# A change to a kernel

A Trainium2 kernel in raw Bass. Each change is traced through the code before it is run; then its result is given, and at the end why.

## The inputs

From the reference program:

~~~python
D_MODEL = 2048
BATCH = 1
SEQ = 512
DEPTH = 1
CTX_LEN = 256
GRID_W = 64
N_DIR = 2
D_MIX = D_MODEL
SSD_WIDTH = D_MIX // 2
GDN_WIDTH = D_MIX - SSD_WIDTH
SSD_HEAD_DIM = 64
SSD_HEADS = SSD_WIDTH // SSD_HEAD_DIM
SSD_GROUPS = 2
SSD_HEADS_PER_GROUP = SSD_HEADS // SSD_GROUPS
SSD_STATE = 128
SSD_CONV_DIM = SSD_WIDTH + 2 * SSD_GROUPS * SSD_STATE
GDN_HEAD_DIM = 128
GDN_HEADS = GDN_WIDTH // GDN_HEAD_DIM
GDN_CONV_DIM = 3 * GDN_WIDTH
CONV_K = 5
CHUNK = 128
EPS = 1e-6
OFF_XBC = D_MIX
OFF_DT = OFF_XBC + SSD_CONV_DIM
OFF_QKV = OFF_DT + N_DIR * SSD_HEADS
OFF_BETA = OFF_QKV + GDN_CONV_DIM
OFF_ALPHA = OFF_BETA + N_DIR * GDN_HEADS
IN_DIM = OFF_ALPHA + N_DIR * GDN_HEADS
DEPTH_2 = 2
N_MEM = 256
W_MEM = D_MODEL // 4
W_CONV = (D_MODEL - W_MEM) // 2
W_DIFF = D_MODEL - W_MEM - W_CONV
W_MIX = W_CONV + W_DIFF + W_MEM
CONV_GROUP_DIM = 128
CONV_GROUPS = W_CONV // CONV_GROUP_DIM
CONV_WIDTH = 3
DIFF_V_DIM = 128
DIFF_HALF_DIM = 64
MEM_HEAD_DIM = 128
def setup_inputs(seed=0):
    out = dict(first_inputs(seed))
    for name, value in second_inputs(seed + 1).items():
        if name != "x":
            out[name + "_2"] = value
    return out
def setup_inputs(seed=0):
    import zlib
    import numpy as np
    out = dict(_drawn_inputs(seed))
    spreads = {}
    factors = {'c_ctx': 3.634,
     'b_ada': 3.205,
     'conv_ssd_b': 5.177,
     'ssd_d': 3.224,
     'ssd_norm_w': 2.763,
     'gdn_norm_w': 4.775,
     'conv_b_2': 6.095,
     'diff_q_norm_g_2': 7.679,
     'diff_k_norm_g_2': 8.0,
     'lambda_k2_2': 5.373,
     'diff_head_norm_g_2': 7.5,
     'mem_norm_g_2': 8.0,
     'mem_q_norm_g_2': 8.0,
     'mem_k_norm_g_2': 8.0}
    for name, (base, spread) in spreads.items():
        noise = np.random.default_rng([zlib.crc32(name.encode()), seed]).standard_normal(out[name].shape)
        drawn = base * np.exp(spread * noise) if base else spread * noise
        out[name] = jnp.asarray(drawn.astype(out[name].dtype))
    for name, factor in factors.items():
        out[name] = (out[name] * factor).astype(out[name].dtype)
    return out
~~~

## The kernel

This version passes the check below. Parts that the changes do not touch are left out, as marked.

~~~python
import numpy as np
import concourse.bass as bass
from concourse import mybir
from contextlib import ExitStack
F32 = mybir.dt.float32
F32R = mybir.dt.float32r
BF16 = mybir.dt.bfloat16
ACT = mybir.ActivationFunctionType
ALU = mybir.AluOpType
AX = mybir.AxisListType
P = 128
D = 2048
KT = D // P
LAT, CTX = 512, 256
TOK = LAT + CTX
EPS = 1e-6
GRID = 64
TAPS = 5
SSD_W, SSD_H, SSD_P, SSD_N, SSD_G = 1024, 16, 64, 128, 2
GDN_W, GDN_H = 1024, 8
XBC = SSD_W + 2 * SSD_G * SSD_N
# ... lines 22 to 25 left out
NSMALL = 2 * SSD_H + 4 * GDN_H
LCH, CCH = LAT // P, CTX // P
NCH = LCH + CCH
# ... lines 29 to 31 left out
LAYERS = 2
W_CONV, W_DIFF, W_MEM = 768, 768, 512
IN2 = 4 * W_CONV + 4 * W_DIFF + 2 * W_MEM
MEMTOK = 256
DH, MH = W_DIFF // P, W_MEM // P
# ... lines 37 to 43 left out
def constants():
# ... lines 45 to 68 left out
    bias = (-slopes[None, :, None] * dist[:, None, :]).astype(np.float32)
# ... lines 70 to 77 left out
COL = {}
# ... lines 79 to 81 left out
        COL[_name] = _t * P + _at
        _at += _n
NMOD = 2 * KT
COL["mod"] = len(ROWS) * P
NCOL = COL["mod"] + 2 * NMOD
class Phase:
# ... lines 88 to 97 left out
    def sb(self, name, shape, dt=F32, side=None):
        return self.ctx.enter_context(self.nc.sbuf_tensor(f"{self.name}_{name}", shape, dt, side=side))
    def pb(self, name, n=512):
        return self.ctx.enter_context(self.nc.psum_tensor(f"{self.name}_{name}", [P, n], F32))
    def sem(self, name):
        self.sems.append(self.nc.alloc_semaphore(f"{self.name}_{name}"))
        return self.sems[-1]
def bc(ap, n, at):
    v = ap.unsqueeze(at)
    shape = list(v.shape)
    shape[at] = n
    return v.to_broadcast(shape)
def front_inputs(inp):
# ... lines 111 to 114 left out
    for rows in ROWS:
        for name, n in rows:
# ... lines 117 to 119 left out
            params[:, COL[name]:COL[name] + n] = v.reshape(n, P).T
    cT = np.concatenate([inp["c"].reshape(KT, P), inp["c_ctx"].reshape(KT, P)]).T
    return {
        "w_ada": blocks(inp["w_ada"][0], 3 * D // 512),
        "w_kv": np.concatenate([blocks(w, 2 * W_MEM // 512) for w in inp["w_mem_kv_2"]]),
        "xT": np.concatenate([inp["x"][0], inp["ctx"][0]]).T,
        "memT": inp["mem_2"][0].T,
# ... lines 127 to 154 stand in the diff
        cact = ph.sb("cact", [P, 2 * KT])
        c_wide = ph.sb("c_wide", [P, KT, P // GROUPS])
        sel = ph.sb("sel", [P, 2])
        rows = ph.sb("rows", [P, 2, 512])
        memT, msq, xsq = ph.sb("memT", [P, KT, MEMTOK]), ph.sb("msq", [P, 2, 4, MEMTOK]), ph.sb("xsq", [P, XBUF, TOK])
        u_hi, u_lo = ph.sb("u_hi", [P, KT, MEMTOK], F32R), ph.sb("u_lo", [P, KT, MEMTOK], F32R)
        mrs, ones = ph.sb("mrs", [P, MEMTOK]), ph.sb("ones", [P, P])
        acc, pst, kvb = ([ph.pb(f"{n}{j}") for j in range(2)] for n in ("acc", "pst", "kvb"))
# ... lines 163 to 176 stand in the diff
        def strip(kt):
            n = P // GROUPS
            return slice(kt % GROUPS * n, (kt % GROUPS + 1) * n)
        with nc.Block() as block:
            @block.sync
            def _(sp):
                def store_kv(r):
                    for j in range(2):
                        sp.wait_ge(kv_taken, 2 * r + j + 1)
                        row = r % 2 * 512 + j * 256
# ... lines 187 to 207 stand in the diff
                    if i - DEEP in kv_at and kv_at[i - DEEP] < NK - 1:
                        store_kv(kv_at[i - DEEP])
                for i, (t, h) in enumerate(unit_order()[:W_DEEP]):
                    sp.dma_start(unit_stage[:, i, :, :].rearrange("p k n -> p (k n)"), dr.in_units[t, h]).then_inc(unit_loaded[i], 16)
                for r in range(NK):
                    if r not in [q for i, q in kv_at.items() if i + DEEP < NU and q < NK - 1]:
                        store_kv(r)
            @block.tensor
            def _(pe):
                pe.wait_ge(c_placed, 1)
                def turn_rows(b):
                    pe.wait_ge(row_ready, b + 1)
                    pe.wait_ge(sel_ready, 1)
                    for m in range(4):
# ... lines 222 to 228 stand in the diff
                        pe.wait_ge(w_loaded[i % DEEP], 16 * (i // DEEP + 1))
                        for k in range(UK):
                            kt = 2 * u + k
                            mm = pe.matmul(acc[b % 2][strip(kt), :], c_wide[:, kt, :], stage[:, i % DEEP, k, :],
# ... lines 233 to 242 stand in the diff
                            for m in range(4):
                                for n, (w, ut) in enumerate(((whi, u_hi), (whi, u_lo), (wlo, u_hi))):
                                    mm = pe.matmul(kvb[m // 2][:, m % 2 * 256:(m % 2 + 1) * 256], w[:, split_no[i] % SLOTS, k, m * P:(m + 1) * P], ut[:, kt, :],
                                                   start=(kt == n == 0 and m % 2 == 0), stop=(kt == KT - 1 and n == 2), skip_group_check=True)
                    mm.then_inc(unit_done, 1)
                    if i in rows_at:
                        turn_rows(rows_at[i])
                    if i in msq_at:
                        q = msq_at[i]
                        if q == 0:
                            pe.wait_ge(ones_loaded, 32)
                        pe.wait_ge(m_squared, q + 1)
                        for k in range(4):
                            mm = pe.matmul(mst[:, 0:MEMTOK], ones[:], msq[:, q % 2, k, :], start=(q == k == 0), stop=(q == k == 3))
                        mm.then_inc(m_summed, 1)
                    if i == XVAR_AT - 1:
# ... lines 259 to 267 stand in the diff
                act.activation(cact[:], cact[:], ACT.Silu).then_inc(act_done, 1)
                act.wait_ge(act_done, 1)
                act.wait_ge(c_zeroed, 1)
# ... lines 271 to 284 stand in the diff
                    if kind == "k":
# ... lines 286 to 295 stand in the diff
                        if k >= XBUF:
                            act.wait_ge(x_added, k - XBUF + 2)
                        act.activation(xsq[:, k % XBUF, :], x_sb[:, k, :], ACT.Square).then_inc(x_squared, 1)
# ... lines 299 to 333 stand in the diff
                        j = split_no[i]
                        dve.wait_ge(hi_ready, j + 1)
                        for k in range(UK):
# ... lines 337 to 342 stand in the diff
                        if k:
                            dve.tensor_tensor(xsq[:, k % XBUF, :], xsq[:, k % XBUF, :], xsq[:, (k - 1) % XBUF, :], ALU.add)
                        dve.drain().then_inc(x_added, 1)
                    if i == XVAR_AT:
                        dve.wait_ge(x_summed, 1)
# ... lines 348 to 356 stand in the diff
                        dve.tensor_tensor(x_sb[:, k, :], x_sb[:, k, :], rs[:], ALU.mult)
                    if i in take_at:
# ... lines 359 to 374 stand in the diff
W_UK = 4
W_U = KT // W_UK
W_DEEP, W_LEAD = 5, 3
# ... lines 378 to 385 left out
    for t, (kind, n) in enumerate(W_TILES):
# ... lines 387 to 401 left out
class Handover:
    def __init__(self, ph, room):
        self.ph = ph
# ... lines 405 to 407 left out
        self.c_loaded, self.eps_ready = ph.sem("c_loaded"), ph.sem("eps_ready")
# ... lines 409 to 421 left out
def gdn_rows(src, i, at):
    return src[at + i * GDN_GW:at + (i + 1) * GDN_GW, :].rearrange("(k p) t -> p k t", p=P)
# ... lines 424 to 430 stand in the diff
    tile_no = {tile: t for t, tile in enumerate(W_TILES)}
    LEAD = W_LEAD
    seq = unit_order()
    NU = len(seq)
    last = [seq.index((t, W_U - 1)) for t in range(len(W_TILES))]
# ... lines 436 to 439 left out
        return LAT if W_TILES[t][0] in ("q", "z") else TOK
# ... lines 441 to 491 left out
    assert max(gate_at) + 3 < early_square and EARLY0 + 22 < NU
    with Phase(nc, "proj") as ph:
# ... lines 494 to 500 stand in the diff
        bias, rate = ph.sb("bias", [NSMALL, 2]), ph.sb("rate", [NSMALL, 1])
        gacc = ph.sb("gacc", [P, 512])
# ... lines 503 to 522 left out
        def banks(t):
            if t == LEAD - 1:
                return s1, s2
            n = (t + 1) % 2 if t < LEAD else t % 2
            return lat[n], ctx[n]
# ... lines 528 to 534 stand in the diff
        dec_d, dec_a, dec_p, dec_done, arow_stored = (ph.sem(n) for n in ("dec_d", "dec_a", "dec_p", "dec_done", "arow_stored"))
        turned, taken, cb_done, cb_taken = ph.sem("turned"), ph.sem("taken"), ph.sem("cb_done"), ph.sem("cb_taken")
# ... lines 537 to 560 left out
        def conv_cols(t, tap):
            kind, n = W_TILES[t]
            if kind in ("x", "B", "C"):
                ch = {"x": 0, "B": 8, "C": 10}[kind] + n
                w0, b0 = COL["conv_ssd_w"] + tap * (XBC // P) + ch, COL["conv_ssd_b"] + ch
                return cols[:, w0:w0 + 1], cols[:, b0:b0 + 1]
            w0 = COL["conv_gdn_w"] + tap * (3 * GDN_W // P) + {"q": 0, "k": 8, "v": 16}[kind] + n
# ... lines 568 to 586 left out
        with nc.Block() as block:
            @block.sync
            def _(sp):
# ... lines 590 to 600 left out
                def load_gate(j):
                    if j == 0:
                        for n in range(2):
                            sp.wait_ge(kv_stored[n], 16 * LAYERS * 2 * W_MEM // 512)
# ... lines 605 to 607 left out
                    sp.dma_start(wg[:, j % 2, :], dr.w_ada[2 * D // 512 + q, kt // 2, :, kt % 2 * 512:(kt % 2 + 1) * 512]).then_inc(g_loaded[j % 2], 16)
                def load_early():
                    def const(t, at, n):
                        sp.dma_start(t, dr.consts[:, at:at + n]).then_inc(early.c_loaded, 16)
# ... lines 612 to 626 left out
                for i in range(NU + TAIL):
                    if DEEP <= i < NU:
                        sp.wait_ge(lo_ready, i - DEEP + 1)
                        sp.dma_start(stage[:, i % DEEP, :, :].rearrange("p k n -> p (k n)"), dr.in_units[seq[i][0], seq[i][1]])\
                            .then_inc(w_loaded[i % DEEP], 16)
# ... lines 632 to 718 left out
            def _(pe):
                def start_unit(i):
                    t, hu = seq[i]
                    if hu == 0 and t >= LEAD:
                        before = user_before(t)
                        if is_conv(before):
                            pe.wait_ge(taps_done, conv_no[before] + 1)
                        else:
                            pe.wait_ge(evacuated, before + 1)
                    pe.wait_ge(lo_ready, i + 1)
                def products(i, k):
                    t, hu = seq[i]
                    kt = hu * UK + k
                    if t < LEAD:
                        pe.wait_ge(u_left, kt + 1)
# ... lines 734 to 781 left out
                def sum_squares(n):
                    if n == 0:
                        pe.wait_ge(c_loaded, 48)
                    pe.wait_ge(squared, n + 1)
                    pe.matmul(s1[:], ones[:], tmp[:, n % 2, :], start=(n % 4 == 0), stop=(n % 4 == 3)).then_inc(summed, 1)
                def decay(i):
                    if i == 17:
                        pe.wait_ge(dec_d, 3)
                        pe.wait_ge(taps_done, conv_no[LEAD - 1] + 1)
# ... lines 791 to 805 left out
                def early_sums():
                    pe.wait_ge(early.c_loaded, 64)
# ... lines 808 to 813 left out
                def between(i):
# ... lines 815 to 823 left out
                    if i in cb_at:
# ... lines 825 to 834 stand in the diff
                for i in range(LEAD, NU):
# ... lines 836 to 838 left out
                    mm.then_inc(unit_done, 1)
                    between(i)
            @block.scalar
            def _(act):
                def split(i):
                    act.wait_ge(w_loaded[i % DEEP], 16 * (i // DEEP + 1))
                    if i >= SLOTS:
# ... lines 846 to 858 stand in the diff
                    act.wait_ge(unit_done, last[t] + 1)
                    lat_t, ctx_t = banks(t)
                    if kind == "s":
                        act.wait_ge(u_left, KT)
                        act.activation(raw[:, 0:LAT], lat_t[0:NSMALL, :], ACT.Copy)
                        act.activation(raw[:, LAT:TOK], ctx_t[0:NSMALL, 0:CTX], ACT.Copy)
# ... lines 865 to 879 left out
                def decay(i):
                    if i == 15:
# ... lines 882 to 886 left out
                        act.activation(ab, ab, ACT.Exp, scale=-1.0).then_inc(dec_a, 1)
                    if i == 17:
# ... lines 889 to 891 left out
                        act.activation(sg, lnu, ACT.Exp, scale=-1.0).then_inc(dec_a, 1)
# ... lines 893 to 898 left out
                def exponential(n):
                    act.wait_ge(e_masked, n + 1)
                    for d in range(2):
                        for c in range(LCH):
                            op = act.activation(E[:, n % 2, d, c, :], E[:, n % 2, d, c, :], ACT.Exp,
                                                bias=tq[:, Q_NA, c, n + d * SSD_H:n + d * SSD_H + 1])
                    op.then_inc(e_ready, 1)
                def early_parts(i):
                    if i == early_square:
                        act.wait_ge(early.kc_loaded, 16)
                        act.wait_ge(g_summed, D // 512)
                        act.activation(csq, early.kT[:, :, LAT:TOK], ACT.Square).then_inc(early.kc_squared, 1)
# ... lines 911 to 914 left out
                    if i == early_log:
                        act.wait_ge(early.eps_ready, 1)
                        act.wait_ge(cs_done, 1)
                        for c, bank in enumerate((s1, s2)):
                            act.activation(csq[:, 2 * c:2 * c + 2, :], bank[:].rearrange("p (h t) -> p h t", h=2), ACT.Ln, bias=early.eps[:, 1:2])
                    if i == early_root:
                        act.drain()
                        act.activation(csq, csq, ACT.Exp, scale=-0.5).then_inc(early.kc_root, 1)
                    if i in early_decay_lat:
                        d, half = early_decay_lat[i]
# ... lines 925 to 937 stand in the diff
                        if k < KT:
                            move_u(k)
                        if k <= KT:
                            round_u(k - 1)
                for i in range(LEAD * W_U, NU + TAIL):
                    if i < NU:
                        split(i)
# ... lines 945 to 953 left out
                    if i in sum_at:
# ... lines 955 to 958 left out
                        act.activation(tmp[:, n % 2, :], zt[:, n % 4, :], ACT.Square).then_inc(squared, 1)
                    if i - 1 in norm_at:
                        act.wait_ge(var_ready, norm_at[i - 1] + 1)
                        act.activation(rsg, rsg, ACT.Sqrt).then_inc(root_ready, 1)
                    early_parts(i)
            @block.vector
            def _(dve):
                def split(i):
# ... lines 967 to 969 left out
                def left_u(k):
                    dve.wait_ge(u_rounded, k + 1)
                    dve.tensor_tensor(u_lo[:, k, :], x[:, k, :], u_hi[:, k, :].bitcast(F32), ALU.subtract).then_inc(u_left, 1)
# ... lines 973 to 987 left out
                def decay(i):
                    if i == 14:
                        dve.wait_ge(evacuated, 1)
                        dve.wait_ge(b_loaded, 64)
                        dve.tensor_scalar(xs, raw, bias[:, 0:1], None, ALU.add).then_inc(dec_d, 1)
# ... lines 993 to 1040 left out
                def take(e):
                    kind, n, part = e
                    dve.wait_ge(turned, turn_no[e] + 1)
                    if kind == "y":
                        dve.wait_ge(evacuated, tile_no["z", n] + 1)
                        dve.tensor_tensor(zt[:, n % 4, :], tb[:], zt[:, n % 4, :], ALU.mult).then_inc(taken, 1)
                        return
                    c0, nch = (0, LCH) if part == 0 else (LCH, CCH)
                    dst = b_tok[:, c0:c0 + nch, :] if kind == "b" else x_tok[:, c0:c0 + nch, n % 4 * P:(n % 4 + 1) * P]
                    dve.tensor_copy(dst, tb[:, 0:nch * P].rearrange("p (c e) -> p c e", c=nch)).then_inc(taken, 1)
                def step(s):
                    g, t, d = s
                    c, r0 = SCAN[d][t], d * SSD_H + g * HG
                    if s in off_no:
# ... lines 1055 to 1058 left out
                        dve.tensor_tensor(by_head(tmp[:, n % 2, :]), by_head(s2[:]), heads(tq[:, Q_EA, c, r0:r0 + HG]), ALU.mult).then_inc(tmp_ready, 1)
# ... lines 1060 to 1097 left out
                def early_shift(n, chunks, loaded, shifted):
                    d, h = divmod(n, GDN_HG)
                    if n == 0:
                        dve.wait_ge(loaded, 32)
                        dve.wait_ge(early.c_loaded, 64)
# ... lines 1103 to 1114 left out
                        dve.wait_ge(early.kc_root, 1)
                        dve.tensor_tensor(early.kT[:, :, LAT:TOK], early.kT[:, :, LAT:TOK], csq, ALU.mult).then_inc(early.kc_unit, 1)
# ... lines 1117 to 1127 stand in the diff
                split(2)
                for i in range(LEAD, LEAD * W_U):
                    split(i)
# ... lines 1131 to 1133 left out
                for i in range(LEAD * W_U, NU + TAIL):
                    if i < NU:
                        split(i)
# ... lines 1137 to 1153 left out
                    if i in norm_at:
                        dve.wait_ge(summed, 4 * norm_at[i] + 4)
                        dve.tensor_scalar(rsg, s1[:], 1.0 / GW, EPS, ALU.mult, ALU.add).then_inc(var_ready, 1)
# ... lines 1157 to 1166 left out
def gdn(nc, dr, cols, tq, ident, pre):
    HG, GW, LV = GDN_HG, GDN_GW, GDN_LV
# ... lines 1169 to 1172 left out
    SLOTS = range(1, LV)
# ... lines 1174 to 1217 left out
    with Phase(nc, "gdn") as ph:
# ... lines 1219 to 1230 left out
        r, vn, vp, S, Sd = (ph.sb(n, [P, 2, GW]) for n in ("r", "vn", "vp", "S", "Sd"))
# ... lines 1232 to 1236 left out
        c_loaded, eps_ready, tt_zeroed = pre.c_loaded, pre.eps_ready, ph.sem("tt_zeroed")
# ... lines 1238 to 1279 left out
        with nc.Block() as block:
# ... lines 1281 to 1522 left out
            def _(act):
                act.wait_ge(eps_ready, 1)
                def take(e):
                    i, kind, c = e
                    if kind in ON_DVE:
                        return
                    bank = Y[item_no[e] % 2]
                    act.wait_ge(item_done, item_no[e] + 1)
                    if kind in ("v", "k"):
                        if i and c < LCH:
                            for d in range(2):
                                act.wait_ge(r_ready[d], i * NCH)
                                act.wait_ge(ds_done[d], i * (NCH - 1))
                        op = act.activation(item_target(e), bank[:], ACT.Copy)
                    if kind in ("kk", "kq"):
                        if i:
                            for d in range(2):
                                if kind == "kq":
                                    act.wait_ge(attn_ready[d], LCH * i)
                                else:
                                    act.wait_ge(at_ready[d], NCH * (i - 1) + CCH if c >= LCH else NCH * i)
                        op = act.activation(item_target(e), bank[:], ACT.Copy)
                    if kind == "cs":
                        op = act.activation(sk[:, 2 * c:2 * c + 2, 0:CTX], bank[:].rearrange("p (h t) -> p h t", h=2), ACT.Ln, bias=eps[:, 1:2])
                    if kind == "ks":
                        op = act.activation(sk[:, c, :], bank[:], ACT.Ln, bias=eps[:, 1:2])
                    if kind == "qs":
                        op = act.activation(sq[:, c, :], bank[:], ACT.Ln, bias=eps[:, 0:1], scale=float(P))
                    if kind == "lu":
                        for d in range(2):
                            op = act.activation(per_head(TT[early(d), d, i % 2, :])[:, :, late(d)], per_head(bank[early(d), 0:BW]), ACT.Copy)
                    op.then_inc(item_a, 1)
# ... lines 1555 to 1697 left out
            def _(dve):
                dve.wait_ge(c_loaded, 64)
                def take(e):
                    i, kind, c = e
                    if kind not in ON_DVE:
                        return
                    bank = Y[item_no[e] % 2]
                    dve.wait_ge(item_done, item_no[e] + 1)
                    if kind == "lg":
                        dve.tensor_scalar(QL[:], bank[:, 0:BW], -1.0, None, ALU.mult).then_inc(item_d, 1)
                        return
                    if kind == "o":
                        if c == 0:
                            dve.wait_ge(z_loaded, 16 * (i + 1))
                        dve.scalar_tensor_tensor(out=zT[:, c, :], in0=bank[:], scalar=cols[:, COL["gdn_norm_w"]:COL["gdn_norm_w"] + 1],
                                                 in1=zT[:, c, :], op0=ALU.mult, op1=ALU.mult).then_inc(item_d, 1)
                        return
# ... lines 1715 to 1882 left out
CT = W_CONV // P
# ... lines 1884 to 1900 left out
NU = len(UNITS)
U_OUT = 2 * N_IN
UK = KT // 2
# ... lines 1904 to 1930 left out
def layers(nc, dr, cols, c_lat, ident, rs, x, x_rs):
# ... lines 1932 to 1938 left out
    DEEP, SLOTS, LEAD = 4, 4, 3
# ... lines 1940 to 1949 left out
        for t, (kind, _) in enumerate(TILES):
# ... lines 1951 to 1957 left out
        at = [(7, "mk", 0), (11, "mk", 1)]
# ... lines 1959 to 1964 left out
        for beat, kind, n in sorted(at):
# ... lines 1966 to 1975 left out
        at = [(7, "mv", 0), (8, "mv", 1)]
# ... lines 1977 to 1980 left out
        for beat, kind, n in sorted(at):
# ... lines 1982 to 1991 left out
    with Phase(nc, "lay") as ph:
        stage = ph.sb("stage", [P, DEEP, UK, P])
        whi, wlo = ph.sb("whi", [P, SLOTS, UK, P], F32R), ph.sb("wlo", [P, SLOTS, UK, P], F32R)
        u_hi, u_lo = ph.sb("u_hi", [P, KT, LAT], F32R), ph.sb("u_lo", [P, KT, LAT], F32R)
# ... lines 1996 to 1998 left out
        sc = x[:, DH + MH:KT, :]
# ... lines 2000 to 2026 left out
        w_loaded = [ph.sem(f"w_loaded{j}") for j in range(DEEP)]
        hi_ready, lo_ready, unit_done = ph.sem("hi_ready"), ph.sem("lo_ready"), ph.sem("unit_done")
        u_made, u_rounded, u_left = (ph.sem(n) for n in ("u_made", "u_rounded", "u_left"))
        c_loaded, lam_loaded, mk_loaded, mv_loaded = (ph.sem(n) for n in ("c_loaded", "lam_loaded", "mk_loaded", "mv_loaded"))
# ... lines 2031 to 2062 left out
        with nc.Block() as block:
# ... lines 2064 to 2193 left out
                def start_unit(i):
                    l, j = divmod(i, NU)
                    t, h = UNITS[j]
                    if h == 0:
                        first_use(l, t)
                    pe.wait_ge(lo_ready, NX + i + 1)
# ... lines 2200 to 2360 left out
            def _(act):
                def split(i):
# ... lines 2363 to 2418 left out
                def invert(e):
                    l, kind, n = norms[e]
                    scale, at = eps_of[kind]
# ... lines 2422 to 2428 left out
                def take(e):
                    l, kind, n = turns[e]
                    act.wait_ge(turned, e + 1)
                    if kind == "mv":
                        act.wait_ge(mpv_done, 2 * MH * l)
                        dst = mv_tok[:, n, :]
                    if kind == "v":
                        act.wait_ge(pv_done, LCH * (l * DH + n))
                        dst = four[:, 3, :]
                    if kind == "p":
                        blk = l * DH * LCH + n
                        if blk >= 2:
                            act.wait_ge(pv_done, blk - 1)
                        dst = PT[:, blk % 2].rearrange("p k q -> p (k q)")
                    if kind == "m":
                        act.wait_ge(mpv_done, 2 * (l * MH + n // 2))
                        dst = mPT[:, n % 2, :]
                    act.activation(dst, tb[:], ACT.Copy).then_inc(taken, 1)
# ... lines 2447 to 2554 left out
            def _(dve):
                def split(i):
# ... lines 2557 to 2563 left out
                def make_gamma():
                    dve.wait_ge(g_turned, 1)
                    b0, w0 = COL["b_ada"] + 2 * KT, COL["post_norm_w"]
# ... lines 2567 to 2606 left out
                def evacuate(l, t):
# ... lines 2608 to 2628 left out
                    if kind == "x":
# ... lines 2630 to 2632 left out
                        w0, b0 = COL["conv_w_2"] + 3 * l * CT + n, COL["conv_b_2"] + l * CT + n
# ... lines 2634 to 2661 left out
                def scale(e):
# ... lines 2663 to 2768 left out
                for i in range(NQ_ALL + 1):
# ... lines 2770 to 2795 left out
                    if i == 5:
# ... lines 2797 to 2800 left out
                        dve.tensor_reduce(lam[:], lamp[:].rearrange("p n (l e) -> p (n l) e", l=LAYERS), AX.X, ALU.add).then_inc(lam_sum, 1)
# ... lines 2802 to 2821 left out
def program(nc, dr):
    with Phase(nc, "all") as whole:
        cols = whole.sb("cols", [P, NCOL])
        ident = whole.sb("ident", [P, P])
        rs = whole.sb("rs", [P, TOK])
        c_lat = whole.sb("c_lat", [P, KT])
        with Phase(nc, "mixers") as ph:
            tq = ph.sb("tq", [P, NQ, NCH, NSMALL])
            x_sb = ph.sb("x_sb", [P, KT, TOK])
            early = Handover(ph, x_sb[:].rearrange("p k t -> p (k t)"))
# ... lines 2832 to 2841 stand in the diff
            layers(nc, dr, cols, c_lat, ident, rs, x, x_rs)
def kernel(**inputs):
# ... lines 2844 to 2847 left out
    arrays, dr = {}, {}
    laid_out = {name: inputs[name] for name in INPUTS} | front_inputs(inputs)
    for name, a in laid_out.items():
        a = np.ascontiguousarray(a)
        arrays[f"in_{name}_dram"] = a
        dr[name] = nc.dram_tensor(f"in_{name}_dram", a.shape, mybir.dt.from_np(a.dtype), kind="ExternalInput").ap()
# ... lines 2854 to 2856 left out
        dr[name] = nc.dram_tensor(f"{name}_dram", a.shape, F32, kind="ExternalInput").ap()
    for name, shape in SCRATCH.items():
        dr[name] = nc.dram_tensor(f"scr_{name}", shape, F32, kind="Internal").ap()
# ... lines 2860 to 2863 left out
~~~

## The check

Each version is built for the chip and then run in the instruction-level simulator with its race detector on. The run must end, and the outputs must be finite and agree with the reference within bounds. A version can fail by a data race, a semaphore race, a deadlock, NaN or inf, wrong values, a read of memory that it has not written, or a refusal by the build. The simulator fills memory that was never written with NaN and refuses most reads of bytes that still belong to an earlier tile. The race detector takes semaphore waits and drains, with what follows from them, as order. Queue order serves between TensorE's matmuls and transposes, except in the row-tile case below; on another engine it does not order a compute instruction's write after an earlier compute instruction's read, whatever the distance. It also counts as data races, when nothing orders them, two engines on one PSUM bank and 32-partition quadrant, reads included; two matmuls from different row tiles of one tiling mode into one bank and quadrant; and two Pool instructions in which different Q7 cores both read or both write the same 16 partitions, the cores being counted from each operand's start partition. A wait on an engine's compute instruction covers its earlier compute instructions. Most reads of SBUF or PSUM bytes last written under another tensor's name are refused, padding included.

## Change 1, to the kernel above

~~~diff
--- before.py
+++ after.py
@@ -127,28 +127,45 @@
         "params": params,
         "cT": cT,
     }
-def front(nc, dr, cols, c_lat, ident, x_sb, rs, unit_stage, unit_loaded, obuf, kv_stored):
+EARLY_MOVES = 2
+def shift_and_scale(act, x, cols, sc, k):
+    m0 = COL["mod"]
+    for n, (at, w) in enumerate(((0, LAT), (LAT, CTX))):
+        op = act.activation(x[:, k, at:at + w], x[:, k, at:at + w], ACT.Identity,
+                            bias=cols[:, m0 + NMOD * n + k:m0 + NMOD * n + k + 1], scale=sc[:, n, k:k + 1])
+    return op
+def front(nc, dr, cols, c_lat, ident, x_sb, rs, unit_stage, unit_loaded, obuf, kv_stored, sc):
     UK, UN, DEEP, SLOTS = 2, KT // 2, 8, 4
-    NB, NK, LEAD = 2 * D // 512, LAYERS * 2 * W_MEM // 512, 16
-    ORDER = "a" * LEAD + "k" * 10 + "kaaakaa" * 9 + "kaaa" + "kkk"
+    NB, NK, LEAD = 2 * D // 512, LAYERS * 2 * W_MEM // 512, 4
+    ORDER = "a" * LEAD + "kaa" * 8 + "kkaa" + "kaa" * 6 + "kkaa" + "kaa" * 14
+    HOLD = 1
     units = {"a": iter([("a", b, u) for b in range(NB) for u in range(UN)]), "k": iter([("k", r, u) for r in range(NK) for u in range(UN)])}
     seq = [next(units[kind]) for kind in ORDER]
     NU = len(seq)
     assert NU == (NB + NK) * UN
+    pe_order, held = [], []
+    for i, (kind, b, u) in enumerate(seq):
+        (held if kind == "k" else pe_order).append(i)
+        if kind == "a" and u % 2 and len(held) > HOLD:
+            pe_order.append(held.pop(0))
+    pe_order += held
+    done_no = {i: n + 1 for n, i in enumerate(pe_order)}
     XBUF, GROUPS = 4, 4
     split = [i for i in range(NU) if seq[i][0] == "k"]
     split_no = {i: j for j, i in enumerate(split)}
     last_of = {(kind, b): i for i, (kind, b, u) in enumerate(seq) if u == UN - 1}
-    MEM_LOAD, MSQ_AT = 1, 6
-    X_LOAD, XSQ_AT = LEAD + 1, LEAD + 14
-    msq_at = {MSQ_AT + q: q for q in range(4)}
-    x_load_at = {X_LOAD + 3 * g: g for g in range(4)}
-    xsq_at = {XSQ_AT + 2 * k: k for k in range(KT)}
-    XVAR_AT = XSQ_AT + 2 * KT + 1
-    scale_at = {XVAR_AT + 4 + k: k for k in range(KT)}
-    take_at = {last_of["a", b] + 2: b for b in range(NB) if last_of["a", b] + 2 < NU}
-    rows_at = {max(last_of["a", b] + 3, LEAD + b): b for b in range(NB) if last_of["a", b] + 3 < NU}
-    kv_at = {last_of["k", r] + 2: r for r in range(NK) if last_of["k", r] + 2 < NU}
+    square_at = {6: 0, 8: 1, 12: 2, 14: 3}
+    msq_at = {8: 0, 10: 1, 14: 2, 16: 3}
+    MVAR_AT = 18
+    x_load_at = {9 + 12 * g: g for g in range(4)}
+    xsq_at = {i + 2 + 2 * k: 4 * g + k for i, g in x_load_at.items() for k in range(4)}
+    XVAR_AT = max(xsq_at) + 4
+    root_at = {XVAR_AT + 3 + 2 * n: n for n in range(3)}
+    scale_at = {XVAR_AT + 8 + 3 * k // 2: k for k in range(KT)}
+    take_at = {last_of["a", b] + 3: b for b in range(NB - 1)}
+    rows_at = {pe_order[done_no[last_of["a", b]]]: b for b in range(NB)}
+    kv_at = {last_of["k", r] + 5: r for r in range(NK - 1)}
+    assert max(scale_at) < NU and max(kv_at) < NU
     with Phase(nc, "front") as ph:
         stage = ph.sb("stage", [P, DEEP, UK, 512])
         whi, wlo = ph.sb("whi", [P, SLOTS, UK, 512], F32R), ph.sb("wlo", [P, SLOTS, UK, 512], F32R)
@@ -163,14 +180,13 @@
         turned, mst = ph.pb("turned"), ph.pb("mst")
         w_loaded = [ph.sem(f"w_loaded{j}") for j in range(DEEP)]
         hi_ready, lo_d, unit_done = (ph.sem(n) for n in ("hi_ready", "lo_d", "unit_done"))
-        c_loaded, ones_loaded, cols_loaded, mem_loaded = (ph.sem(n) for n in ("c_loaded", "ones_loaded", "cols_loaded", "mem_loaded"))
+        c_loaded, ones_loaded, cols_loaded, mem_loaded = *(ph.sem(n) for n in ("c_loaded", "ones_loaded", "cols_loaded")), [ph.sem(f"mem_loaded{q}") for q in range(4)]
         x_loaded = [ph.sem(f"x_loaded{g}") for g in range(4)]
         act_done, c_zeroed, c_placed, sel_ready = (ph.sem(n) for n in ("act_done", "c_zeroed", "c_placed", "sel_ready"))
-        m_squared, m_summed, m_var, m_root, m_scaled, m_hi, m_lo = (
-            ph.sem(n) for n in ("m_squared", "m_summed", "m_var", "m_root", "m_scaled", "m_hi", "m_lo"))
+        m_squared, m_summed, m_var, m_root, m_hi, m_lo = (ph.sem(n) for n in ("m_squared", "m_summed", "m_var", "m_root", "m_hi", "m_lo"))
         x_squared, x_added, x_summed, var_ready, root_ready = (ph.sem(n) for n in ("x_squared", "x_added", "x_summed", "var_ready", "root_ready"))
         row_ready, mod_turned = ph.sem("row_ready"), ph.sem("mod_turned")
-        kv_taken = ph.sem("kv_taken")
+        kv_taken, sc_ready = ph.sem("kv_taken"), ph.sem("sc_ready")
         def gain(r, kt):
             at = COL["mem_norm_g_2"] + r // 2 * KT + kt
             return cols[:, at:at + 1]
@@ -187,21 +203,20 @@
                         sp.dma_start(dr.mkvT[r // 2][row:row + 256, :].rearrange("(m p) t -> p m t", p=P),
                                      obuf[:, j, :].rearrange("p (m t) -> p m t", m=2)).then_inc(kv_stored[j], 16)
                 sp.dma_start(cact[:], dr.cT).then_inc(c_loaded, 16)
+                for q in range(4):
+                    sp.dma_start(memT[:, 4 * q:4 * q + 4, :], dr.memT.rearrange("(k p) t -> p k t", p=P)[:, 4 * q:4 * q + 4, :]).then_inc(mem_loaded[q], 16)
                 for i, (kind, b, u) in enumerate(seq):
                     if i >= DEEP:
                         if i - DEEP in split_no:
                             sp.wait_ge(lo_d, split_no[i - DEEP] + 1)
                         else:
-                            sp.wait_ge(unit_done, i - DEEP + 1)
+                            sp.wait_ge(unit_done, done_no[i - DEEP])
                     src = dr.w_ada[b, u] if kind == "a" else dr.w_kv[b, u]
                     sp.dma_start(stage[:, i % DEEP, :, :].rearrange("p k n -> p (k n)"), src).then_inc(w_loaded[i % DEEP], 16)
                     if i == 0:
                         sp.dma_start(ident[:], dr.consts[:, C_ID:C_ID + P]).then_inc(ones_loaded, 16)
                         sp.dma_start(ones[:], dr.consts[:, C_ONES:C_ONES + P]).then_inc(ones_loaded, 16)
                         sp.dma_start(cols[:, 0:len(ROWS) * P], dr.params).then_inc(cols_loaded, 16)
-                    if i == MEM_LOAD:
-                        for q in range(4):
-                            sp.dma_start(memT[:, 4 * q:4 * q + 4, :], dr.memT.rearrange("(k p) t -> p k t", p=P)[:, 4 * q:4 * q + 4, :]).then_inc(mem_loaded, 16)
                     if i in x_load_at:
                         g = x_load_at[i]
                         sp.dma_start(x_sb[:, 4 * g:4 * g + 4, :], dr.xT.rearrange("(k p) t -> p k t", p=P)[:, 4 * g:4 * g + 4, :]).then_inc(x_loaded[g], 16)
@@ -222,7 +237,8 @@
                         at = (4 * b + m) * 2
                         mm = pe.matmul(turned[:, at:at + 2], rows[:, b % 2, m * P:(m + 1) * P], sel[:], start=True, stop=True)
                     mm.then_inc(mod_turned, 1)
-                for i, (kind, b, u) in enumerate(seq):
+                for i in pe_order:
+                    kind, b, u = seq[i]
                     if kind == "a":
                         if u == 0 and b >= 2:
                             pe.wait_ge(row_ready, b - 1)
@@ -233,10 +249,10 @@
                                            start=(kt < GROUPS), stop=(kt >= KT - GROUPS))
                     else:
                         if u == 0:
-                            if b == 0:
-                                pe.wait_ge(m_lo, 4)
-                            else:
+                            if b:
                                 pe.wait_ge(kv_taken, 2 * b)
+                        if b == 0:
+                            pe.wait_ge(m_lo, u // 2 + 1)
                         pe.wait_ge(lo_d, split_no[i] + 1)
                         for k in range(UK):
                             kt = 2 * u + k
@@ -259,9 +275,6 @@
                         pe.wait_ge(x_added, KT)
                         pe.matmul(pst[0][:], ones[:], xsq[:, (KT - 1) % XBUF, 0:LAT], start=True, stop=True)
                         pe.matmul(pst[1][:, 0:CTX], ones[:], xsq[:, (KT - 1) % XBUF, LAT:TOK], start=True, stop=True).then_inc(x_summed, 1)
-                for b in range(NB):
-                    if b not in rows_at.values():
-                        turn_rows(b)
             @block.scalar
             def _(act):
                 act.wait_ge(c_loaded, 16)
@@ -271,14 +284,7 @@
                 act.activation(c_wide[:, :, 0:2].rearrange("p k v -> p v k"), cact[:].rearrange("p (v k) -> p v k", v=2), ACT.Copy).then_inc(c_placed, 1)
                 act.activation(c_lat[:], cact[:, 0:KT], ACT.Copy)
                 for q in range(4):
-                    act.wait_ge(mem_loaded, 64)
-                    if q >= 2:
-                        act.wait_ge(m_summed, q - 1)
-                    act.activation(msq[:, q % 2, :, :], memT[:, 4 * q:4 * q + 4, :], ACT.Square).then_inc(m_squared, 1)
-                act.wait_ge(m_var, 1)
-                act.activation(mrs[:], mrs[:], ACT.Sqrt).then_inc(m_root, 1)
-                for q in range(4):
-                    act.wait_ge(m_scaled, q + 1)
+                    act.wait_ge(mem_loaded[q], 16)
                     act.activation(u_hi[:, 4 * q:4 * q + 4, :], memT[:, 4 * q:4 * q + 4, :], ACT.Copy).then_inc(m_hi, 1)
                 act.wait_ge(cols_loaded, 16)
                 for i, (kind, b, u) in enumerate(seq):
@@ -286,10 +292,18 @@
                         j = split_no[i]
                         act.wait_ge(w_loaded[i % DEEP], 16 * (i // DEEP + 1))
                         if j >= SLOTS:
-                            act.wait_ge(unit_done, split[j - SLOTS] + 1)
+                            act.wait_ge(unit_done, done_no[split[j - SLOTS]])
                         for k in range(UK):
                             op = act.activation(whi[:, j % SLOTS, k, :], stage[:, i % DEEP, k, :], ACT.Copy, scale=gain(b, 2 * u + k))
                         op.then_inc(hi_ready, 1)
+                    if i in square_at:
+                        q = square_at[i]
+                        if q >= 2:
+                            act.wait_ge(m_summed, q - 1)
+                        act.activation(msq[:, q % 2, :, :], memT[:, 4 * q:4 * q + 4, :], ACT.Square).then_inc(m_squared, 1)
+                    if i == MVAR_AT + 1:
+                        act.wait_ge(m_var, 1)
+                        act.activation(mrs[:], mrs[:], ACT.Sqrt).then_inc(m_root, 1)
                     if i in xsq_at:
                         k = xsq_at[i]
                         act.wait_ge(x_loaded[k // 4], 16)
@@ -299,35 +313,31 @@
                     if i == XVAR_AT + 2:
                         act.wait_ge(var_ready, 1)
                         act.activation(rs[:], rs[:], ACT.Sqrt).then_inc(root_ready, 1)
+                act.wait_ge(sc_ready, 1)
+                for k in range(EARLY_MOVES):
+                    shift_and_scale(act, x_sb, cols, sc, k)
             @block.vector
             def _(dve):
                 dve.memset(c_wide[:], 0.0)
                 dve.drain().then_inc(c_zeroed, 1)
                 def take(b):
-                    dve.wait_ge(unit_done, last_of["a", b] + 1)
+                    dve.wait_ge(unit_done, done_no[last_of["a", b]])
                     if b >= 2:
                         dve.wait_ge(mod_turned, b - 1)
                     dve.tensor_copy(rows[:, b % 2, :], acc[b % 2][:]).then_inc(row_ready, 1)
                 def take_kv(r):
-                    dve.wait_ge(unit_done, last_of["k", r] + 1)
+                    dve.wait_ge(unit_done, done_no[last_of["k", r]])
                     for j in range(2):
                         if r:
                             dve.wait_ge(kv_stored[j], 16 * r)
-                        dve.tensor_copy(obuf[:, j, :], kvb[j][:]).then_inc(kv_taken, 1)
+                        dve.tensor_tensor(obuf[:, j, :].rearrange("p (m t) -> p m t", m=2), kvb[j][:].rearrange("p (m t) -> p m t", m=2),
+                                          bc(mrs[:], 2, 1), ALU.mult).then_inc(kv_taken, 1)
+                for q in range(4):
+                    dve.wait_ge(m_hi, q + 1)
+                    at = slice(4 * q, 4 * q + 4)
+                    dve.tensor_tensor(u_lo[:, at, :], memT[:, at, :], u_hi[:, at, :].bitcast(F32), ALU.subtract).then_inc(m_lo, 1)
                 dve.wait_ge(ones_loaded, 32)
                 dve.tensor_reduce(sel[:], ident[:].rearrange("p (g r) -> p r g", g=GROUPS)[:, 0:2, :], AX.X, ALU.add).then_inc(sel_ready, 1)
-                dve.wait_ge(m_summed, 4)
-                dve.tensor_scalar(mrs[:], mst[:, 0:MEMTOK], 1.0 / D, EPS, ALU.mult, ALU.add).then_inc(m_var, 1)
-                dve.wait_ge(m_root, 1)
-                dve.reciprocal(mrs[:], mrs[:])
-                dve.drain()
-                for q in range(5):
-                    if q < 4:
-                        dve.tensor_tensor(memT[:, 4 * q:4 * q + 4, :], memT[:, 4 * q:4 * q + 4, :], bc(mrs[:], 4, 1), ALU.mult).then_inc(m_scaled, 1)
-                    if q:
-                        dve.wait_ge(m_hi, q)
-                        at = slice(4 * q - 4, 4 * q)
-                        dve.tensor_tensor(u_lo[:, at, :], memT[:, at, :], u_hi[:, at, :].bitcast(F32), ALU.subtract).then_inc(m_lo, 1)
                 dve.wait_ge(cols_loaded, 16)
                 for i, (kind, b, u) in enumerate(seq):
                     if kind == "k":
@@ -337,6 +347,13 @@
                             op = dve.scalar_tensor_tensor(out=wlo[:, j % SLOTS, k, :], in0=stage[:, i % DEEP, k, :], scalar=gain(b, 2 * u + k),
                                                           in1=whi[:, j % SLOTS, k, :].bitcast(F32), op0=ALU.mult, op1=ALU.subtract)
                         op.then_inc(lo_d, 1)
+                    if i == MVAR_AT:
+                        dve.wait_ge(m_summed, 4)
+                        dve.tensor_scalar(mrs[:], mst[:, 0:MEMTOK], 1.0 / D, EPS, ALU.mult, ALU.add).then_inc(m_var, 1)
+                    if i == MVAR_AT + 2:
+                        dve.wait_ge(m_root, 1)
+                        dve.reciprocal(mrs[:], mrs[:])
+                        dve.drain()
                     if i - 2 in xsq_at:
                         k = xsq_at[i - 2]
                         dve.wait_ge(x_squared, k + 1)
@@ -348,9 +365,10 @@
                         for n, w in enumerate((LAT, CTX)):
                             op = dve.tensor_scalar(rs[:, LAT * n:LAT * n + w], pst[n][:, 0:w], 1.0 / D, EPS, ALU.mult, ALU.add)
                         op.then_inc(var_ready, 1)
-                    if i == XVAR_AT + 3:
+                    if i in root_at:
+                        part = rs[:, root_at[i] * CTX:(root_at[i] + 1) * CTX]
                         dve.wait_ge(root_ready, 1)
-                        dve.reciprocal(rs[:], rs[:])
+                        dve.reciprocal(part, part)
                         dve.drain()
                     if i in scale_at:
                         k = scale_at[i]
@@ -359,16 +377,20 @@
                         take(take_at[i])
                     if i in kv_at:
                         take_kv(kv_at[i])
-                for b in range(NB):
-                    if b not in take_at.values():
-                        take(b)
-                for r in range(NK):
-                    if r not in kv_at.values():
-                        take_kv(r)
+                take(NB - 1)
                 dve.wait_ge(mod_turned, NB)
                 b0, m0 = COL["b_ada"], COL["mod"]
                 dve.tensor_tensor(cols[:, m0:m0 + 2 * NMOD].rearrange("p (v n) -> p v n", v=2),
                                   turned[:, 0:2 * NMOD].rearrange("p (n v) -> p v n", v=2), bc(cols[:, b0:b0 + NMOD], 2, 1), ALU.add)
+                dve.drain()
+                s0, w0 = m0 + KT, COL["pre_norm_w"]
+                for n in range(2):
+                    dve.scalar_tensor_tensor(out=sc[:, n, :], in0=cols[:, s0 + NMOD * n:s0 + NMOD * n + KT], scalar=1.0, in1=cols[:, w0:w0 + KT],
+                                             op0=ALU.add, op1=ALU.mult)
+                dve.drain().then_inc(sc_ready, 1)
+                for r in range(NK):
+                    if r not in kv_at.values():
+                        take_kv(r)
 Q_NA, Q_EA, Q_ETOT, Q_DT, Q_DTEND = range(5)
 Q_BETA, Q_NEA, Q_BEND = Q_DT, Q_DT, Q_DTEND
 NQ = 5
@@ -424,7 +446,7 @@
 def gdn_col(tq, q, i, c, d, h, first, n=1):
     at = i * GDN_HG + first + d * GDN_H + h
     return tq[:, q, c, at:at + n]
-def project_and_scan(nc, dr, cols, c_lat, x, stage, w_loaded, wg, kv_stored, tq, ident, early):
+def project_and_scan(nc, dr, cols, c_lat, x, stage, w_loaded, wg, kv_stored, tq, ident, sc, early):
     UK, DEEP, SLOTS, OB = W_UK, W_DEEP, 4, 3
     GW, HG = SSD_W // SSD_G, SSD_H // SSD_G
     W = NCH * NSMALL
@@ -494,7 +516,6 @@
         u_hi, u_lo = ph.sb("u_hi", [P, KT, TOK], F32R), ph.sb("u_lo", [P, KT, TOK], F32R)
         whi, wlo = ph.sb("whi", [P, SLOTS, UK, P], F32R), ph.sb("wlo", [P, SLOTS, UK, P], F32R)
         obuf = ph.sb("obuf", [P, OB, TOK])
-        sc = ph.sb("sc", [P, 2, KT])
         bcT = ph.sb("bcT", [P, 2, TOK])
         cb, ones = ph.sb("cb", [P, LCH, P]), ph.sb("ones", [P, P])
         dsk = ph.sb("dsk", [P, SSD_H])
@@ -528,7 +549,7 @@
         def user_before(t):
             return t - LEAD if t < LEAD + 2 else t - 2
         hi_ready, lo_ready, unit_done = ph.sem("hi_ready"), ph.sem("lo_ready"), ph.sem("unit_done")
-        sc_ready, moved, u_rounded, u_left = (ph.sem(n) for n in ("sc_ready", "moved", "u_rounded", "u_left"))
+        moved, u_rounded, u_left = (ph.sem(n) for n in ("moved", "u_rounded", "u_left"))
         evacuated, taps_done, silu_done = ph.sem("evacuated"), ph.sem("taps_done"), ph.sem("silu_done")
         stored = [ph.sem(f"stored{j}") for j in range(OB)]
         zeroed, c_loaded, b_loaded, cum_loaded = ph.sem("zeroed"), ph.sem("c_loaded"), ph.sem("b_loaded"), ph.sem("cum_loaded")
@@ -825,10 +846,10 @@
                         cb_of(cb_at[i])
                     if i in sum_at:
                         sum_squares(sum_at[i])
-                for n in range(LEAD):
-                    start_unit(n)
                 for k in range(UK):
                     for n in range(LEAD):
+                        if k == 0:
+                            start_unit(n)
                         mm = products(n, k)
                         if k == UK - 1:
                             mm.then_inc(unit_done, 1)
@@ -846,13 +867,10 @@
                         act.wait_ge(unit_done, i - SLOTS + 1)
                     act.activation(whi[:, i % SLOTS, :, :], stage[:, i % DEEP, :, :], ACT.Copy).then_inc(hi_ready, 1)
                 def move_u(k):
-                    m0 = COL["mod"]
-                    for n, (at, w) in enumerate(((0, LAT), (LAT, CTX))):
-                        op = act.activation(x[:, k, at:at + w], x[:, k, at:at + w], ACT.Identity,
-                                            bias=cols[:, m0 + NMOD * n + k:m0 + NMOD * n + k + 1], scale=sc[:, n, k:k + 1])
-                    op.then_inc(moved, 1)
+                    shift_and_scale(act, x, cols, sc, k).then_inc(moved, 1)
                 def round_u(k):
-                    act.wait_ge(moved, k + 1)
+                    if k >= EARLY_MOVES:
+                        act.wait_ge(moved, k + 1 - EARLY_MOVES)
                     act.activation(u_hi[:, k, :], x[:, k, :], ACT.Copy).then_inc(u_rounded, 1)
                 def evacuate(t):
                     kind, n = W_TILES[t]
@@ -925,13 +943,10 @@
                         act.wait_ge(early.el_shifted[d], 1)
                         part = early.lat_part(d)[:, 2 * half:2 * half + 2, :]
                         act.activation(part, part, ACT.Exp).then_inc(early.el_ready[d], 1)
-                act.wait_ge(sc_ready, 1)
-                move_u(0)
                 split(0)
                 round_u(0)
                 split(1)
                 split(2)
-                move_u(1)
                 for i in range(LEAD, LEAD * W_U):
                     split(i)
                     for k in u_at.get(i, ()):
@@ -1117,11 +1132,6 @@
                 dve.memset(early.eps[:, 0:1], EPS * P)
                 dve.memset(early.eps[:, 1:2], EPS).then_inc(early.eps_ready, 1)
                 dve.memset(bias[:], 0.0).then_inc(zeroed, 1)
-                m0, w0 = COL["mod"] + KT, COL["pre_norm_w"]
-                for n in range(2):
-                    dve.scalar_tensor_tensor(out=sc[:, n, :], in0=cols[:, m0 + NMOD * n:m0 + NMOD * n + KT], scalar=1.0, in1=cols[:, w0:w0 + KT],
-                                             op0=ALU.add, op1=ALU.mult)
-                dve.drain().then_inc(sc_ready, 1)
                 split(0)
                 left_u(0)
                 split(1)
@@ -2832,10 +2842,11 @@
             with Phase(nc, "tokens") as tokens:
                 kv_out, kv_stored = tokens.sb("kv_out", [P, 2, 512]), [tokens.sem(f"kv_stored{j}") for j in range(2)]
                 unit_stage = tokens.sb("unit_stage", [P, W_DEEP, W_UK, P])
+                sc = tokens.sb("sc", [P, 2, KT])
                 unit_loaded = [tokens.sem(f"unit_loaded{j}") for j in range(W_DEEP)]
-                front(nc, dr, cols, c_lat, ident, x_sb, rs, unit_stage, unit_loaded, kv_out, kv_stored)
+                front(nc, dr, cols, c_lat, ident, x_sb, rs, unit_stage, unit_loaded, kv_out, kv_stored, sc)
                 early.allocate()
-                project_and_scan(nc, dr, cols, c_lat, x_sb[:], unit_stage, unit_loaded, kv_out, kv_stored, tq, ident, early)
+                project_and_scan(nc, dr, cols, c_lat, x_sb[:], unit_stage, unit_loaded, kv_out, kv_stored, tq, ident, sc, early)
             gdn(nc, dr, cols, tq, ident, early)
         with Phase(nc, "stream") as ph:
             x, x_rs = ph.sb("x", [P, KT, LAT]), ph.sb("x_rs", [P, LAT])
~~~

### Trace

1. The hunks in order.
- `front` constants: new `ORDER`, `HOLD`, `pe_order`, `done_no`, and new beats for squares, sums, x loads, roots, takes, rows and kv. `shift_and_scale` and `EARLY_MOVES` are added.
- Semaphores: `mem_loaded` becomes four, `m_scaled` goes, `sc_ready` moves here.
- SP: memT loads come first, and stage reuse waits on `done_no`.
- PE: walks `pe_order`, waits for `m_lo` per quarter, and loses the tail `turn_rows`.
- ACT: u_hi is made from unscaled memT. Squares of memT into `msq` move into the loop, as does the Sqrt of `mrs`. Two x moves end the stream.
- DVE: u_lo comes first, `mrs` is made at beats 18 to 20, kv rows are multiplied by `mrs`, `rs` gets its reciprocal in thirds, and `sc` is made at the end.
- `project_and_scan`: takes `sc`, drops its own copy, and moves only x tiles from 2 on.
- `program`: allocates `sc` in `tokens`.

2. Unit counts. NB = 8, NK = 4, UN = 8. Letters a: 4+16+2+12+2+28 = 64. Letters k: 8+2+6+2+14 = 32. NU = 96, so the assert on NU holds. The k units sit at 4, 7, 10, ..., 25, 28, 29, 32, ..., 47, 50, 51, 54, ..., 93. The last a units of rows 0, 1, 2 are 9, 21, 34; row 7 ends at 95.

3. `pe_order` by hand. A k is held, and one is popped after an a of odd u only when `len(held) > HOLD`, that is, with two or more held.
- Units 0 to 3 go straight in. Unit 4 is held. Units 5 and 6 go in (one held, no pop). Unit 7 is held. Units 8 and 9 go in, then 4 pops.
- Unit 10 is held; 11, 12, then 7. Unit 13 is held; 14, 15, then 10. Unit 16 is held; 17, 18, then 13. Unit 19 is held; 20, 21, then 16.
The order is 0 1 2 3 5 6 8 9 4 11 12 7 14 15 10 17 18 13 20 21 16 and on. At the end three are left: 87, 90, 93. `done_no[95]` is 92, so `rows_at` has a unit for row 7 (84) and the removed tail is not missed.

4. Stage and weight slots. SP reloads slot i % 8 after `lo_d` for a k unit, and `lo_d` follows `hi_ready`, so both readers are done. For an a unit it waits for `done_no[i - DEEP]`. ACT rewrites `whi` slot j % 4 after `done_no[split[j - SLOTS]]`. For j = 18 (unit 54) that is unit 44, popped after 53, which does not need 54. No cycle here.

5. Is the sum of squares still in order q = 0, 1, 2, 3? `msq_at = {8: 0, 10: 1, 14: 2, 16: 3}` is tested on the PE with `if i in msq_at`, where i now comes from `pe_order`. Unit 14 stands before unit 10. So PE runs q = 0 at unit 8, q = 2 at unit 14, q = 1 at unit 10, q = 3 at unit 16. The additions commute, and start (q0) and stop (q3) stay first and last, so the order alone does no harm to the bank.

6. Do the counts still protect `msq`? ACT squares at 6, 8, 12, 14 for q = 0, 1, 2, 3 into slot q % 2, with `act.wait_ge(m_summed, q - 1)` for q >= 2.
- q = 2 (slot 0) waits for 1, given by q0's sum. Correct.
- q = 3 (slot 1) waits for 2. The second `m_summed` now comes from q = 2 at unit 14, not from q = 1. ACT may then write `msq[:, 1, :, :]`, while PE has yet to read q = 1 from that slot at unit 10.

7. Does another wait order that read against the write? PE's q = 1 has `pe.wait_ge(m_squared, 2)`, already met by ACT's second square. Unit 15 waits for `w_loaded[7]`, whose load follows the `lo_d` of unit 7. Unit 10 waits for `lo_d` 3, which rests on ACT's beat 10, before beat 14. `turn_rows(0)` at unit 4 rests on `take(0)` at DVE beat 12, which follows no ACT beat past 10. None covers ACT's fourth square, and ACT's wait covers PE only through unit 14. The q = 1 read and the q = 3 write of slot 1 have no order. ACT and PE are separate processors that synchronize only through semaphores, as the Trainium skill's "Trainium Architecture — The Big Picture" states. If the write lands first, quarter 3 is counted twice and quarter 1 is lost.

8. Can both accesses be reached? PE reaches q2 with `m_squared` 3, given by ACT beat 12. ACT beat 13 is j = 3 and has no slot wait, so beat 14 issues once `m_summed` is 2. PE then runs 15 and 10: stage 15 needs `lo_d` 2, and unit 10 needs `m_lo` for u = 2, that is 2, already given. Both are reached.

9. Further along, `done_no[21]` is 20, so `rows_at[16] = 1`. In the PE body `if i in rows_at` precedes `if i in msq_at`, so at unit 16 PE first waits for `row_ready` 2. That comes from `take(1)` at DVE beat 24. DVE beat 18 waits for `m_summed` 4, whose fourth increment is q = 3 after that same `turn_rows(1)`. DVE and PE wait on each other for ever. This is a second fault, at PE position 21, behind the race at position 15.

10. The remainder, briefly. `mrs` scaling per token commutes with the product over features, and its column axis matches `m t`. One PSUM input in that multiply is legal. `rs` thirds: 3 × 256 = 768 = TOK. `sc` is written in `front` under `tokens` before both readers, with a drain before `sc_ready`. ACT's closing moves of x tiles 0 and 1 follow `sc_ready`, which DVE posts after all `scale_at` beats (XVAR_AT = 55, last scale 85).

11. Weighing. Both faults stand on every schedule: slot 1 of `msq` has no order between ACT's q = 3 square and PE's q = 1 sum, and the wait cycle at unit 16 cannot be passed. The unordered pair is executed earlier, before the streams stop, so with the detector on a data race is the forecast. The deadlock would be named instead if the stop is reported ahead of the race.

Verdict before the run: it fails with a data race (chance of passing: 2 in 100).

### Result

The version failed with a data race.

~~~text
RaceCondition: Single-core race (core 0)
READ(front_msq) without proper synchronization with prior op WRITE(front_msq) which is Activation instruction #21, but this READ is only synchronized with Activation instructions through #17.
Prior Instruction I-1391 : ACT Activation wait:S[front_m_summed]>=2 out=[dt.float32@front_msq_set+1024:[[2048, 128], [1, 1024]]] in=[dt.float32@front_memT_set+3072:[[4096, 128], [1, 1024]], 0, 1, 0] func=ActivationFunctionType.Square  update:S[front_m_squared]++1
Current Instruction I-404 :  PE Matmult wait:S[front_m_squared]>=2 out=[dt.float32@front_mst_set:[[512, 128], [1, 256]]] in=[dt.float32@front_msq_set+1024:[[2048, 128], [1, 256]], dt.float32@front_ones_set:[[128, 128], [1, 128]]] start_tensor_calc=False stop_tensor_calc=False tile_size=(128, 128) tile_position=(0, 0) 
~~~

## Trying a fix

Steps 6 and 7 found it: ACT's `m_summed` >= 2 lets it write `front_msq` slot 1 (+1024) while PE's unit 10 sum reads it. Step 9's `turn_rows(1)` cycle, and another at unit 56 against `kv_at[52]`, come from the same mixing of beats with `pe_order`.

~~~diff
--- before.py
+++ after.py
@@ -156,5 +156,5 @@
     last_of = {(kind, b): i for i, (kind, b, u) in enumerate(seq) if u == UN - 1}
     square_at = {6: 0, 8: 1, 12: 2, 14: 3}
-    msq_at = {8: 0, 10: 1, 14: 2, 16: 3}
+    msq_at = {8: 0, 12: 1, 14: 2, 18: 3}
     MVAR_AT = 18
     x_load_at = {9 + 12 * g: g for g in range(4)}
@@ -165,5 +165,5 @@
     take_at = {last_of["a", b] + 3: b for b in range(NB - 1)}
     rows_at = {pe_order[done_no[last_of["a", b]]]: b for b in range(NB)}
-    kv_at = {last_of["k", r] + 5: r for r in range(NK - 1)}
+    kv_at = {last_of["k", r] + 10: r for r in range(NK - 1)}
     assert max(scale_at) < NU and max(kv_at) < NU
     with Phase(nc, "front") as ph:
~~~

PE meets units 8, 12, 14, 18 in that order, all before `turn_rows(1)` at unit 16. `XVAR_AT` is 57: PE's unit 56 waits for DVE beat 55, yet `take_kv(1)` at beat 52 awaited unit 47, which follows 56. Beats 35, 57, 79 clear that; unit 50, which needs `kv_taken` 4, follows 59, and the stores still precede the next takes. Left-out lines and values remain the main risk. Chance of passing: 85 in 100.

The patched version passed the check.

The run confirms that both edits together pass; neither edit was tested alone, and the patched version was not run on a chip. The patch cures the order of the sums at its source and adds no wait. It moves each in-loop `take_kv` five beats on, so the next row's wait for `kv_taken` rests on a later beat. The printed code shows no further place to mend.

## Why change 1 failed

A count protects a slot only if it cannot be reached before the last read of that slot is done. The rule follows from `act.wait_ge(m_summed, q - 1)`, which counts sums and does not name quarters. Before the change PE walked `seq` in order, so count 2 meant that quarter 1 was read. A chip is exposed too: by the Trainium skill's "Trainium Architecture — The Big Picture", engines order only through semaphores.

The repair also had to clear wait cycles. A wait placed at a loop beat is safe only if what it waits for does not stand, in the other engine's real order, behind a wait on a later beat of this same loop. `take_kv(1)` at DVE beat 52 needed unit 47, which PE runs after unit 56, and unit 56 needed the sixteenth `x_added` of DVE beat 55. The walk in `seq` order had put 47 before 56.

The trace in hindsight. The forecast was right. Steps 5 to 7 decided it, and the message confirms their pair.

Step 10 is false in "XVAR_AT = 55, last scale 85": `max(xsq_at)` is 53, so `XVAR_AT` is 57 and the last scale beat is 87. Its ordering conclusion stands.

Step 9's cycle at unit 16 is real by the code, though no run reached it. The patched version lacks it, since q = 3 is summed at unit 18, at position 16 of `pe_order` counted from 0, before unit 16 at position 20.

The trace missed the further cycle between DVE beat 52 and PE's unit 56, which the try named and no run showed. In the patched version `take_kv(1)` falls on beat 57, after the beat that unit 56 waits for.

To carry over. When a change reorders one engine's loop, list the new order of every side action keyed by the loop index, and recheck each counting wait on those actions: which increment now meets it, and does that still cover the slot being reused? Then check each wait for a cycle against the new order.
